# A change to a kernel

A Trainium2 kernel in raw Bass. Each change is traced through the code before it is run; then its result is given, and at the end why.

## The inputs

From the reference program:

~~~python
D_MODEL = 1024
BATCH = 1
SEQ = 1024
DEPTH = 1
DEC_BATCH = 1
DEC_SEQ = 64
PAST_LEN = 256
CHUNK = 64
N_META = 16
D_CONV = D_MODEL // 2
CONV_WIDTH = 3
RET_HEADS = 4
RET_HEAD_DIM = 128
D_RET = RET_HEADS * RET_HEAD_DIM
D_MIX = D_CONV + D_RET
D_FF = 4 * D_MODEL
ROPE_BASE = 10000.0
NORM_EPS = 1e-6
GN_EPS = 1e-5
D_IN = 3 * D_CONV + 4 * D_RET
IN_SPLITS = (D_CONV, 2 * D_CONV, 3 * D_CONV, 3 * D_CONV + D_RET, 3 * D_CONV + 2 * D_RET, 3 * D_CONV + 3 * D_RET)
kernel_name = "hymba_shortconv_retnet_stream_step"
_drawn_inputs = setup_inputs
def setup_inputs(seed: int = 0) -> dict:
    key = jax.random.key(seed)
    ks = jax.random.split(key, 14)
    f32 = jnp.float32
    return {
        "x_prompt": jax.random.normal(ks[0], (BATCH, SEQ, D_MODEL), f32),
        "x_sample": jax.random.normal(ks[1], (DEC_BATCH, DEC_SEQ, D_MODEL), f32),
        "state_conv": jax.random.normal(ks[2], (DEPTH, DEC_BATCH, CONV_WIDTH - 1, D_CONV), f32),
        "state_ret": 0.5 * jax.random.normal(ks[3], (DEPTH, DEC_BATCH, RET_HEADS, RET_HEAD_DIM, RET_HEAD_DIM), f32),
        "meta_tokens": jax.random.normal(ks[4], (N_META, D_MODEL), f32),
        "norm_mix_w": 1.0 + 0.02 * jax.random.normal(ks[5], (DEPTH, D_MODEL), f32),
        "w_in": jax.random.normal(ks[6], (DEPTH, D_MODEL, D_IN), f32) * D_MODEL ** -0.5,
        "conv_w": jax.random.normal(ks[7], (DEPTH, CONV_WIDTH, D_CONV), f32) * CONV_WIDTH ** -0.5,
        "ret_gn_w": 1.0 + 0.02 * jax.random.normal(ks[8], (DEPTH, D_RET), f32),
        "w_out": jax.random.normal(ks[9], (DEPTH, D_MIX, D_MODEL), f32) * D_MIX ** -0.5,
        "norm_ffn_w": 1.0 + 0.02 * jax.random.normal(ks[10], (DEPTH, D_MODEL), f32),
        "w_up": jax.random.normal(ks[11], (DEPTH, D_MODEL, D_FF), f32) * D_MODEL ** -0.5,
        "w_down": jax.random.normal(ks[12], (DEPTH, D_FF, D_MODEL), f32) * D_FF ** -0.5,
        "norm_final_w": 1.0 + 0.02 * jax.random.normal(ks[13], (D_MODEL,), f32),
    }
def setup_inputs(seed=0):
    import zlib
    import numpy as np
    out = dict(_drawn_inputs(seed))
    spreads = {}
    factors = {'ret_gn_w': 21.857, 'norm_ffn_w': 10.561, 'norm_final_w': 20.413, 'state_conv': 5.04}
    for name, (base, spread) in spreads.items():
        noise = np.random.default_rng([zlib.crc32(name.encode()), seed]).standard_normal(out[name].shape)
        drawn = base * np.exp(spread * noise) if base else spread * noise
        out[name] = __import__('jax').numpy.asarray(drawn.astype(out[name].dtype))
    for name, factor in factors.items():
        out[name] = (out[name] * factor).astype(out[name].dtype)
    return out
~~~

## The kernel

This version passes the check below. Parts that the changes do not touch are left out, as marked.

~~~python
from contextlib import ExitStack
import numpy as np
import concourse.bass as bass
from concourse import mybir
F32 = mybir.dt.float32
F32R = mybir.dt.float32r
ALU = mybir.AluOpType
ACT = mybir.ActivationFunctionType
P = 128
D = 1024
SEQ = 1024
SAMPLE = 64
PAST = 256
META = 16
DC = 512
HEADS = 4
HD = 128
FF = 4 * D
# ... lines 19 to 21 left out
KT = D // P
TX = META + SEQ + SAMPLE
TY = SEQ + SAMPLE
TP = TY + SAMPLE
TILES = (TY + P - 1) // P
XTILES = (TX + P - 1) // P
BLK = 368
CGX = [(0, 368), (368, 368), (736, 368)]
CGQ = [(0, 368), (368, 368), (736, 352)]
CGC = [(0, 368), (368, 368), (736, 354)]
META_AT = [META - 2, META - 1, *range(META - 2)]
CGY = [(0, 368), (368, 368), (736, 352)]
CONV = [(0, SEQ, META - 2), (SEQ, SAMPLE, META + SEQ)]
# ... lines 35 to 42 stand in the diff
AFTER = {(1, 2): "kC", (1, 3): "UC", (1, 4): "kA", (1, 5): "UA", (2, 2): "sC", (2, 3): "sA", (2, 4): "oC", (2, 5): "oA",
         (3, 0): "kB", (3, 1): "UB", (3, 2): "tC", (3, 3): "tA", (3, 4): "sB", (4, 1): "oB", (4, 5): "tB"}
NS = len(STEPS)
BY_ACT = ["kC", "kA", "kB"]
BY_DVE = [s for s in STEPS if s not in BY_ACT]
# ... lines 48 to 60 left out
D_OF = {"B11": P1, "B21": P2, "T2": P6, "T1": P5, "T3": P7, "T4": P4, "B22": P3}
# ... lines 62 to 72 left out
SUMS = ["T1", "T3", "T2", "T4"]
# ... lines 74 to 78 left out
def constants():
# ... lines 80 to 87 left out
    scale = HD ** -0.5
    for h in range(HEADS):
        lg = np.log(1.0 - 2.0 ** (-5.0 - h))
        head[h, :, :P] = np.where(j[None, :] >= j[:, None], np.exp(-(j[:, None] + 1) * lg), 0.0) * scale
        head[h, :, C_KDEC] = np.exp((P - 1 - j) * lg) * scale
        head[h, SAMPLE:SAMPLE + META, C_KMETA] = np.exp((META - 1 - np.array(META_AT)) * lg) * scale
        head[h, :SAMPLE, C_KSAMP] = np.exp((SAMPLE - 1 - j[:SAMPLE]) * lg) * scale
# ... lines 95 to 99 left out
def build(nc, x_prompt, x_sample, state_conv, state_ret, meta_tokens, norm_mix_w, w_in, conv_w, ret_gn_w,
# ... lines 101 to 103 left out
    with ctx:
        base = (nc.sbuf_base + 31) // 32 * 32
        place = {"at": base}
        def region(size):
            at = place["at"]
            place["at"] = at + (size + 31) // 32 * 32
            return at
        def sb(name, shape, at, dt=F32):
            return nc.alloc_sbuf_tensor_at(name, shape, dt, offset=at)
        r1 = region(2 * KT * TX * 4)
        hn_hi = sb("hn_hi", [P, KT, TX], r1, F32R)
        hn_lo = sb("hn_lo", [P, KT, TX], r1 + KT * TX * 4, F32R)
        wo_hi = sb("wo_hi", [P, KT, D], r1, F32R)
        wo_lo = sb("wo_lo", [P, KT, D], r1 + KT * TX * 4, F32R)
# ... lines 118 to 135 left out
        assert at1 + 2048 <= r1 + 2 * KT * TX * 4
        r2 = region(KT * (TP + TY) * 4)
        v_all = sb("v_all", [P, HEADS, TILES, HD], r2)
        xr = sb("xr", [P, 4, D], r2 + HEADS * TP * 4)
        wv_hi = sb("wv_hi", [P, KT, 512], r2 + KT * TP * 4, F32R)
        wv_lo = sb("wv_lo", [P, KT, 512], r2 + KT * TP * 4 + KT * 2048, F32R)
        wv_raw = sb("wv_raw", [P, KT, 512], r2 + KT * TP * 4 + KT * 2048)
        mid_hi = sb("mid_hi", [P, KT, TP], r2, F32R)
        mid_lo = sb("mid_lo", [P, KT, TY], r2 + KT * TP * 4, F32R)
        ws_hi = sb("ws_hi", [P, 2, 4, P], region(4096), F32R)
        ws_lo = sb("ws_lo", [P, 2, 4, P], region(4096), F32R)
# ... lines 147 to 152 stand in the diff
        kdC = sb("kdC", [P, 2, HD], r_norm + 2048)
        s_in = sb("s_in", [P, HD], r_norm + 3072)
        s_new = sb("s_new", [P, HD], r_norm + 3584)
        ident = sb("ident", [P, P], region(512))
        bn = sb("bn", [P, 4, 6], region(96))
        mv = sb("mv", [P, 2], region(8))
        gs = sb("gs", [P, 3, 4], region(48))
# ... lines 160 to 165 stand in the diff
        y = sb("y", [P, TY], region(TY * 4))
        cos_t = sb("cos_t", [P, TX], region(TX * 4))
        sin_t = sb("sin_t", [P, TX], region(TX * 4))
        qT = sb("qT", [P, SEQ + P], region((SEQ + P) * 4))
        kT = sb("kT", [P, SEQ + P], region((SEQ + P) * 4))
        vg = sb("vg", [P, TY], region(TY * 4))
        sm = sb("sm", [P, 4, P], region(2048))
        on = sb("on", [P, 4, HD], region(2048))
        st = sb("st", [P, 5, HD], region(2560))
        smC = sb("smC", [P, P], region(512))
        onC = sb("onC", [P, HD], region(512))
        rot = sb("rot", [P, BLK], region(BLK * 4))
        hc = sb("hc", [P, NCONST], region(NCONST * 4))
        gnw = sb("gnw", [P, 1], region(4))
        cw = sb("cw", [P, 3], region(12))
        hist = sb("hist", [P, 2], region(8))
        end2 = place["at"]
        place["at"] = r3
        h = sb("h", [P, TILES, D], region(TILES * D * 4))
        r_hw = region(2 * D * 4)
        hw = sb("hw", [P, 2, D], r_hw)
        dr = sb("dr", [P, 2, 2, 512], r_hw)
        r_tmp1 = region(2048)
# ... lines 189 to 193 left out
        ps = [ctx.enter_context(nc.psum_tensor(f"ps{n}", [P, 512], F32)) for n in range(8)]
        def T1(t):
            return (1, 4) if t == 2 else [(2, 5), (6, 7)][t % 2]
        RET = [6, 7]
        def sem(name):
            return ctx.enter_context(nc.semaphore(name))
        eps_ready = sem("eps_ready")
# ... lines 201 to 206 stand in the diff
        wv_lo_pool = sem("wv_lo_pool")
        v_done = sem("v_done")
        v_taken = sem("v_taken")
        act_step = sem("act_step")
        const_in = sem("const_in")
        rope_in = sem("rope_in")
        x_in = [sem(f"x_in{n}") for n in range(4)]
        ss_ready = sem("ss_ready")
        sd_ready = sem("sd_ready")
        xn_ready = sem("xn_ready")
        xt_done = sem("xt_done")
        hn_hi_ready = sem("hn_hi_ready")
        hn_ready = sem("hn_ready")
        raw_in = [sem(f"raw_in{n}") for n in range(4)]
        w_hi = sem("w_hi")
        w_split = sem("w_split")
# ... lines 223 to 299 left out
        for t in range(XTILES):
            seen[t % 4] += 16 * len(x_rows(t))
            X_COUNT.append(seen[t % 4])
        def n_step(name):
            return STEPS.index(name) + 1
        def n_act(name):
            return BY_ACT.index(name) + 1
        def n_dve(name):
            return BY_DVE.index(name) + 1
        H_OUT = HALVES * HEADS
        H_FFN = H_OUT + 2 * KT
        FFN_ORDER = [("up", 1, 0), ("up", 1, 1), ("next", 0, 0), ("next", 0, 1)]
        NF = len(FFN_ORDER)
        def ffn_half(kind, a, half):
            return H_FFN + 2 + FFN_ORDER.index((kind, a, half)) if (kind, a) != ("up", 0) else H_FFN + half
# ... lines 315 to 320 left out
        D_HI = ["B11", "T1", "B21", "T3", "B22", "T2", "T4"]
        D_LO = ["B11", "T1", "B21", "B22", "T4", "T2", "T3"]
# ... lines 323 to 327 left out
        def n_prod(p, q):
            return ORDER.index((p, q)) + 2
        N_SAMPLE = ORDER.index("sample") + 2
        def n_dve_add(p, q):
            return DVE_ADDS.index((p, q)) + 1
        def n_copy(p, q):
            return COPIES.index((p, q)) + 1
        SAMPLE_BANKS = [7, 6]
        def bank_of(p, q):
            return ps[(BANK1 if p in IN_BANK1 else BANK2)[q]]
# ... lines 338 to 354 left out
        def set_of(un):
            return (un + 1) % 2 * 3
        block = ctx.enter_context(nc.Block())
        @block.sync
# ... lines 359 to 365 stand in the diff
                off = UNITS[n // 2][1] + i * P
                s = n % 2
                sp.dma_start(raw[:, s, :].rearrange("p (k c) -> p k c", k=4),
                             w_in_t[:, 4 * (n % 2):4 * (n % 2) + 4, bass.ds(off, P)]).then_inc(raw_in[s], 16)
            def load_wv(k):
                sp.dma_start(wv_raw[:, k, :], w_in_t[:, k, V_OFF:V_OFF + 512]).then_inc(wv_in[k], 16)
            def iteration(i, first):
                for n in range(HALVES):
                    if not (first and n < 2):
                        sp.wait_ge(w_split, i * HALVES + n - 1)
# ... lines 376 to 383 left out
                    if n == 7:
                        sp.wait_ge(ret_dve, i * len(BY_DVE) + n_dve("UC"))
                        sp.dma_start(new_ret_sample[0, 0, bass.ds(i, 1), :, :].rearrange("a p c -> p (a c)"), s_new[:, :]).then_inc(s_new_out, 16)
                    if n == 10:
# ... lines 388 to 394 stand in the diff
            load_x(1)
            for k in range(4, KT):
                load_wv(k)
            load_x(2)
            load_x(3)
            load_in(0, 0)
            load_in(0, 1)
            for t in range(4, XTILES):
                load_x(t)
# ... lines 404 to 410 stand in the diff
            def load_out(m):
                s, _ = raw_slot(H_OUT + m)
                if m >= 2:
                    sp.wait_ge(w_split, H_OUT + m - 3)
                k, nh = KORDER[m // 2], m % 2
                sp.dma_start(raw[:, s, :], w_out_t[:, k, nh * 512:nh * 512 + 512]).then_inc(raw_in[s], 16)
            for m in range(2 * KT):
# ... lines 418 to 422 left out
            sp.dma_start(normw[:, :], norm_ffn_w[0:1, :].broadcast_to([P, D])).then_inc(normw_in, 16)
# ... lines 424 to 432 left out
            def load_ffn(g, kind, a, half, n, extra):
                s, _ = raw_slot(n)
                sp.wait_ge(w_split, n - 3 + extra)
                col = (g * 2 + a + (2 if kind == "next" else 0)) * P
                sp.dma_start(raw[:, s, :].rearrange("p (k c) -> p k c", k=4),
# ... lines 438 to 463 left out
            sp.dma_start(normw[:, :], norm_final_w.rearrange("(a n) -> a n", a=1).broadcast_to([P, D])).then_inc(normw_in, 16)
            for p, t in enumerate(FIN):
# ... lines 466 to 476 left out
        def _(act):
            def split_in(i, n):
                s = n % 2
                act.wait_ge(raw_in[s], 16 * (i * NU + n // 2 + 1))
                if n >= 2 and s == 0:
# ... lines 482 to 488 stand in the diff
                if t >= 1:
                    act.wait_ge(ss_ready, t)
                act.activation(junk[0:n, :], xr[0:n, t % 4, :], ACT.Square, accum_out=small[0:n, t % 4, 0:1]).then_inc(ss_ready, 1)
                act.wait_ge(ss_ready, t + 1)
                act.activation(small[0:n, t % 4, 1:2], small[0:n, t % 4, 0:1], ACT.Sqrt, scale=1.0 / D,
# ... lines 494 to 507 stand in the diff
                if t == XTILES - 1:
                    act.wait_ge(pad_ready, 1)
                act.activation(v_all[0:n, :, t, :], ps[t % 2 * 3][0:n, :].rearrange("p (a c) -> p a c", a=HEADS),
                               ACT.Copy).then_inc(v_taken, 1)
# ... lines 512 to 526 stand in the diff
            root(3)
            hi_parts(2)
            hi_parts(3)
            root(4)
            take_v(1)
            for t in range(2, XTILES):
                if t + 2 < XTILES:
                    hi_parts(t + 2)
                if t + 3 < XTILES:
# ... lines 536 to 540 left out
            def take_unit(i, uname, j):
                un = [x[0] for x in UNITS].index(uname)
                act.wait_ge(proj_done, i * 3 * NU + 3 * un + j + 1)
                col, n = UNITS[un][2][j]
                bank = ps[set_of(un) + j]
# ... lines 546 to 549 left out
                elif j < 2:
                    act.activation(u[:, META + col:META + col + n], bank[:, 0:n], ACT.Copy).then_inc(proj_act, 1)
                else:
                    m = SEQ - col
                    act.activation(u[:, META + col:META + SEQ], bank[:, 0:m], ACT.Copy)
                    act.activation(u[:, META + SEQ + 2:TX + 2], bank[:, m:m + SAMPLE], ACT.Copy)
                    act.activation(u[:, META - 2:META], bank[:, m + SAMPLE:n], ACT.Copy).then_inc(proj_act, 1)
            def take_step(i, name):
                bank = ps[RET[STEPS.index(name) % 2]]
                if name in BY_ACT:
                    act.wait_ge(ret_done, i * NS + n_step(name))
                if name == "kC":
                    act.wait_ge(head_in, 16 * 5 * (i + 1))
                    act.activation(kdC[SAMPLE:SAMPLE + META, 0, :], bank[SAMPLE:SAMPLE + META, 0:HD], ACT.Copy,
                                   scale=hc[SAMPLE:SAMPLE + META, C_KMETA:C_KMETA + 1])
                    act.activation(kdC[0:SAMPLE, 1, :], bank[0:SAMPLE, 0:HD], ACT.Copy,
                                   scale=hc[0:SAMPLE, C_KSAMP:C_KSAMP + 1]).then_inc(ret_act, 1)
                elif name in ("kA", "kB"):
                    act.activation(kd[:, :, :], bank[:, :].rearrange("p (c e) -> p c e", c=4), ACT.Copy,
                                   scale=hc[:, C_KDEC:C_KDEC + 1]).then_inc(ret_act, 1)
                elif name in ("oC", "oA", "oB"):
                    w, n = (1, SAMPLE) if name == "oC" else (4, P)
                    act.wait_ge(var_ready, i * 3 + ["oC", "oA", "oB"].index(name) + 1)
                    act.activation(small[0:n, 1, 0:w], small[0:n, 0, 0:w], ACT.Sqrt).then_inc(gsd_ready, 1)
                elif name in ("tC", "tA", "tB"):
                    act.wait_ge(ret_dve, i * len(BY_DVE) + n_dve(name))
                    col, n = {"tC": (SEQ, SAMPLE), "tA": (0, 512), "tB": (512, 512)}[name]
                    src = onC[:, 0:SAMPLE] if name == "tC" else on[:, :, :].rearrange("p c e -> p (c e)")
                    act.activation(mid_hi[:, bass.ds(i + 4, 1), col:col + n].rearrange("p a c -> p (a c)"), src, ACT.Copy).then_inc(mix_hi_ready, 1)
            def tap0(i):
                act.wait_ge(proj_dve, NX + i * 12 + 9)
                act.wait_ge(head_in, 16 * 5 * (i + 1))
                act.activation(u[:, META + SEQ:META + SEQ + 2], hist[:, :], ACT.Copy).then_inc(act_step, 1)
                act.wait_ge(act_step, i + 1)
                for a, w, s in CONV:
                    last = act.activation(y[:, a:a + w], u[:, s:s + w], ACT.Copy, scale=cw[:, 0:1])
                last.then_inc(tap0_ready, 1)
            def conv_hi(i, j):
                act.wait_ge(proj_dve, NX + i * 12 + 9 + j + 1)
                col, n = CGQ[j]
                act.activation(mid_hi[:, bass.ds(i, 1), col:col + n].rearrange("p a c -> p (a c)"),
                               y[:, col:col + n], ACT.Copy).then_inc(mix_hi_ready, 1)
            def split_out(m):
                s, before = raw_slot(H_OUT + m)
                act.wait_ge(raw_in[s], 16 * (before + 1))
                act.activation(wo_hi[:, m // 2, m % 2 * 512:m % 2 * 512 + 512], raw[:, s, :], ACT.Copy).then_inc(w_hi, 1)
            def iteration(i, last):
                for un in range(NU):
                    for b in range(6):
# ... lines 599 to 608 left out
                            tap0(i)
                        if last and un == NU - 1 and b in (3, 4):
                            if b == 3:
                                act.wait_ge(w_used, NU * HEADS)
                            split_out(2 * b - 6)
# ... lines 614 to 620 stand in the diff
            for m in range(4, 2 * KT):
                if m == 8:
                    act.wait_ge(proj_done, 3 * NU * HEADS)
                split_out(m)
            def ht_hi(p):
# ... lines 626 to 628 left out
                for b in range(2):
                    act.activation(mid_hi[:, 4 * b:4 * b + 4, t * P:t * P + n],
                                   ps[HT_PAIRS[p % 2][b]][:, 0:4 * n].rearrange("p (k c) -> p k c", k=4),
                                   ACT.Copy).then_inc(ht_hi_ready, 1)
            def rms(p):
# ... lines 634 to 642 left out
                act.activation(fin[0:n, t, 2:3], fin[0:n, t, 0:1], ACT.Identity, scale=1.0 / D, bias=eps[0:n, :]).then_inc(ms2_ready, 1)
                act.wait_ge(ms2_ready, 3 * p + 3)
                act.activation(fin[0:n, t, 3:4], fin[0:n, t, 1:2], ACT.Sqrt, scale=1.0 / D, bias=fin[0:n, t, 2:3]).then_inc(sd2_ready, 1)
            def split_ffn(g, kind, a, half):
# ... lines 647 to 649 left out
                act.activation(ws_hi[:, half], raw[:, s, :].rearrange("p (k c) -> p k c", k=4), ACT.Copy).then_inc(w_hi, 1)
# ... lines 651 to 663 left out
            def d_hi(g, name):
                if name in DR:
                    act.wait_ge(dr_in[DR[name]], 16 * g + 16)
                else:
                    act.wait_ge(d_sum, 4 * g + SUMS.index(name) + 1)
                act.activation(do_hi[:, d_slot(name), :], d_source(name), ACT.Copy).then_inc(d_hi_ready, 1)
            def relu(g, a, j):
                col, w = CGY[j]
                act.wait_ge(up_done, 6 * g + 3 * a + UP_ORDER[a].index(j) + 1)
                act.activation(fr[:, a, col:col + w], ps[a * 3 + j][:, 0:w], ACT.Relu).then_inc(relu_done, 1)
            def square(g, a, j):
                col, w = CGY[j]
                act.wait_ge(relu_done, 6 * g + 3 * a + UP_ORDER[a].index(j) + 1)
                act.activation(fr[:, a, col:col + w], fr[:, a, col:col + w], ACT.Square).then_inc(fr_ready, 1)
            def f_hi(g, name):
# ... lines 679 to 683 left out
                dst = sf[:, ["f1", "f2", "f12"].index(name), 0:SAMPLE] if name in ("f1", "f2", "f12") else fo_hi[:, f_slot(name), :]
                act.activation(dst, f_source(name), ACT.Copy).then_inc(f_hi_ready, 1)
            def copy_out(g, p, q):
                k = COPIES.index((p, q))
                act.wait_ge(prod_done, NPROD * g + n_prod(p, q))
                act.wait_ge(pool_add, NCOPY * g + k + 1)
                act.activation(tmp(k), bank_of(p, q)[:, :], ACT.Copy).then_inc(act_copy, 1)
# ... lines 691 to 696 left out
            def group(g, first):
# ... lines 698 to 707 left out
                else:
                    d_hi(g, "B11")
                    d_hi(g, "T1")
# ... lines 711 to 739 left out
                act.wait_ge(f_ready, NF_PARTS * g + F_LO.index("f1") + 2)
                act.activation(sf[:, 3, :], sf[:, 0, :].bitcast(F32), ACT.Copy, scale=-1.0).then_inc(neg_ready, 1)
# ... lines 742 to 754 left out
            def fold(nh):
                act.activation([tmp0, tmp1][nh][0:SAMPLE, :], h[SAMPLE:P, TILES - 1, nh * 512:nh * 512 + 512],
                               ACT.Copy).then_inc(fold_in, 1)
            def fin_source(p, nh):
                t = FIN[p]
                return h[0:SAMPLE, t, nh * 512:nh * 512 + 512] if t == TILES - 1 else ps[FIN_PAIRS[p % 4][nh]][:, :]
            def final_root(p):
# ... lines 762 to 768 left out
                act.activation(fin[0:n, t, 2:3], fin[0:n, t, 0:1], ACT.Identity, scale=1.0 / D, bias=eps[0:n, :]).then_inc(fin_step, 1)
# ... lines 770 to 772 left out
                act.activation(fin[0:n, t, 3:4], fin[0:n, t, 1:2], ACT.Sqrt, scale=1.0 / D, bias=fin[0:n, t, 2:3]).then_inc(fin_sd, 1)
            def final_scale(p):
# ... lines 775 to 779 left out
                act.activation(hw[0:n, p % 2, 512:1024], fin_source(p, 1), ACT.Copy, scale=fin[0:n, t, 0:1]).then_inc(y_scaled, 1)
# ... lines 781 to 818 left out
        def _(dve):
# ... lines 820 to 824 left out
            def mean_square(src, n, slot):
                dve.bn_stats(bn[0:n, 0, :], src[:, 0:512])
                link(dve.bn_stats(bn[0:n, 1, :], src[:, 512:1024]))
                link(dve.bn_aggr(mv[0:n, :], bn[0:n, 0:2, :]))
                link(dve.scalar_tensor_tensor(small[0:n, slot, 0:1], mv[0:n, 0:1], mv[0:n, 0:1], mv[0:n, 1:2], ALU.mult, ALU.add))
                return dve.tensor_scalar(small[0:n, slot, 0:1], small[0:n, slot, 0:1], EPS, None, ALU.add)
# ... lines 831 to 838 stand in the diff
            dve.sem_inc(neg_ready, 1)
            dve.sem_inc(pool_add, 4)
            dve.sem_inc(s_new_out, 1)
            dve.sem_inc(s_end_out, 1)
            dve.memset(eps[:, :], EPS).then_inc(eps_ready, 1)
            dve.memset(on[:, :, :], 0.0).then_inc(warm_ready, 1)
            def normed(t):
# ... lines 846 to 864 stand in the diff
                dve.tensor_tensor(dst[:, at:at + n], bank[:, 0:n], cos_t[:, col:col + n], ALU.mult)
                dve.wait_ge(proj_dve, before)
# ... lines 867 to 874 stand in the diff
            wv_lo_part(2)
# ... lines 876 to 881 stand in the diff
            lo_parts(2)
            lo_parts(3)
            normed(4)
            for t in range(4, XTILES):
                lo_parts(t)
                if t + 1 < XTILES:
# ... lines 888 to 891 left out
            def mix_lo(k, dst, at, src, col, n):
                hi = mid_hi[:, bass.ds(k, 1), col:col + n].rearrange("p a c -> p (a c)").bitcast(F32)
                return dve.tensor_tensor(dst[:, bass.ds(k, 1), at:at + n].rearrange("p a c -> p (a c)"), src, hi, ALU.subtract)
            def take_unit(i, uname, j):
                un = names.index(uname)
                dve.wait_ge(proj_done, i * 3 * NU + 3 * un + j + 1)
                bank = ps[set_of(un) + j]
# ... lines 899 to 903 left out
                elif uname == "c":
                    dve.wait_ge(proj_act, i * 6 + 3 + j + 1)
                    m = min(n, SEQ - col)
                    ins = dve.tensor_tensor(u[:, META + col:META + col + m], bank[:, 0:m], u[:, META + col:META + col + m], ALU.mult)
                    if m < n:
                        dve.tensor_tensor(u[:, META + SEQ + 2:TX + 2], bank[:, m:m + SAMPLE], u[:, META + SEQ + 2:TX + 2], ALU.mult)
                        ins = dve.tensor_tensor(u[:, META - 2:META], bank[:, m + SAMPLE:n], u[:, META - 2:META], ALU.mult)
                    ins.then_inc(proj_dve, 1)
                else:
                    a = col
                    dve.tensor_tensor(y[:, a:a + n], bank[:, 0:n], y[:, a:a + n], ALU.mult).then_inc(proj_dve, 1)
# ... lines 915 to 920 left out
            def conv(i):
# ... lines 922 to 924 left out
                for tap in (1, 2):
                    for a, w, s in CONV:
                        ins = dve.scalar_tensor_tensor(y[:, a:a + w], u[:, s + tap:s + tap + w], cw[:, tap:tap + 1],
                                                       y[:, a:a + w], ALU.mult, ALU.add)
                    link(ins)
            def take_step(i, name):
                bank = ps[RET[STEPS.index(name) % 2]]
                dve.wait_ge(ret_done, i * NS + n_step(name))
                if name == "UC":
# ... lines 934 to 936 left out
                    dve.scalar_tensor_tensor(s_new[:, :], s_in[:, :], hc[:, C_G64:C_G64 + 1], bank[:, HD:2 * HD],
                                             ALU.mult, ALU.add).then_inc(ret_dve, 1)
                elif name in ("UA", "UB"):
# ... lines 940 to 942 left out
                    for c in range(c0, c0 + 4):
                        ins = dve.scalar_tensor_tensor(st[:, (c + 1) % 5, :], st[:, c % 5, :], hc[:, C_G128:C_G128 + 1],
                                                       bank[:, (c - c0) * HD:(c - c0 + 1) * HD], ALU.mult, ALU.add)
# ... lines 946 to 948 left out
                elif name == "sC":
                    dve.tensor_tensor(smC[0:SAMPLE, 0:SAMPLE], bank[0:SAMPLE, 0:SAMPLE], hc[0:SAMPLE, 0:SAMPLE], ALU.mult).then_inc(ret_dve, 1)
                elif name in ("sA", "sB"):
                    mask = hc[:, 0:P].rearrange("p (a j) -> p a j", a=1).broadcast_to([P, 4, P])
                    dve.tensor_tensor(sm[:, :, :], bank[:, :].rearrange("p (c j) -> p c j", c=4), mask, ALU.mult).then_inc(ret_dve, 1)
                elif name in ("oC", "oA", "oB"):
# ... lines 955 to 961 left out
                    dve.tensor_tensor(diff, m_even, m_odd, ALU.subtract)
                    link(dve.tensor_tensor(tot, s_even, s_odd, ALU.add))
                    dve.tensor_scalar(mean, mean, 0.5, None, ALU.mult)
                    link(dve.scalar_tensor_tensor(diff, diff, 0.25, diff, ALU.mult, ALU.mult))
                    link(dve.scalar_tensor_tensor(tot, tot, 1.0 / HD, diff, ALU.mult, ALU.add))
                    ins = dve.tensor_scalar(small[0:n, 0, 0:w], tot, hc[0:n, C_C2:C_C2 + 1], GN_EPS, ALU.mult, ALU.add)
                    ins.then_inc(var_ready, 1)
                    dve.wait_ge(gsd_ready, i * 3 + ["oC", "oA", "oB"].index(name) + 1)
                    link(dve.reciprocal(small[0:n, 2, 0:w], small[0:n, 1, 0:w]))
                    link(dve.tensor_scalar(small[0:n, 3, 0:w], small[0:n, 2, 0:w], hc[0:n, C_C:C_C + 1], None, ALU.mult))
# ... lines 972 to 976 left out
                elif name in ("tC", "tA", "tB"):
# ... lines 978 to 980 left out
                    dve.scalar_tensor_tensor(og, bank[:, 0:n], gnw[:, 0:1], vg[:, col:col + n],
                                             ALU.mult, ALU.mult).then_inc(ret_dve, 1)
                    dve.wait_ge(mix_hi_ready, i * 6 + MIX_PARTS.index(name) + 1)
                    dst, at = (mid_hi, TY) if name == "tC" else (mid_lo, col)
                    mix_lo(i + 4, dst, at, og, col, n).then_inc(mix_ready, 1)
            def split_out(m):
                dve.wait_ge(w_hi, H_OUT + m + 1)
                s, _ = raw_slot(H_OUT + m)
                sl = (slice(None), m // 2, slice(m % 2 * 512, m % 2 * 512 + 512))
                dve.tensor_tensor(wo_lo[sl], raw[:, s, :], wo_hi[sl].bitcast(F32), ALU.subtract).then_inc(w_split, 1)
# ... lines 991 to 1017 left out
            def residual(p):
# ... lines 1019 to 1030 left out
                for nh in range(2):
                    sl = slice(nh * 512, nh * 512 + 512)
# ... lines 1033 to 1037 left out
            def normed_ffn(p):
# ... lines 1039 to 1046 left out
                dve.scalar_tensor_tensor(hw[0:n, p % 2, :], h[0:n, t, :], fin[0:n, t, 0:1], normw[0:n, :],
                                         ALU.mult, ALU.mult).then_inc(hw_ready, 1)
            def ht_lo(p):
                t = OUT_TILES[p]
                n = rows(t)
                for b in range(2):
                    dve.wait_ge(ht_hi_ready, 2 * p + b + 1)
                    sl = (slice(None), slice(4 * b, 4 * b + 4), slice(t * P, t * P + n))
# ... lines 1055 to 1057 left out
            def split_ffn(g, kind, a, half):
                n = ffn_half(kind, a, half)
                s, _ = raw_slot(n)
                dve.wait_ge(w_hi, n + 1 + g * NF)
                dve.tensor_tensor(ws_lo[:, half], raw[:, s, :].rearrange("p (k c) -> p k c", k=4),
                                  ws_hi[:, half].bitcast(F32), ALU.subtract).then_inc(w_split, 1)
# ... lines 1064 to 1081 left out
            def d_low(g, name, parts):
                dve.wait_ge(d_hi_ready, ND_PARTS * g + (D_HI if parts is D_LO else parts).index(name) + 1)
                if name in ("T1", "T2"):
                    dve.wait_ge(d_sum, 4 * g + SUMS.index("T2" if name == "T1" else "T4") + 1)
                i = d_slot(name)
                dve.tensor_tensor(do_lo[:, i, :], d_source(name), do_hi[:, i, :].bitcast(F32), ALU.subtract).then_inc(d_ready, 1)
            def f_low(g, name, parts):
                dve.wait_ge(f_hi_ready, NF_PARTS * g + parts.index(name) + 1)
                if name in ("f1", "f2", "f12"):
                    i = ["f1", "f2", "f12"].index(name)
                    dve.tensor_tensor(sf[:, i, SAMPLE:P], f_source(name), sf[:, i, 0:SAMPLE].bitcast(F32),
                                      ALU.subtract).then_inc(f_ready, 1)
                else:
                    i = f_slot(name)
                    dve.tensor_tensor(fo_lo[:, i, :], f_source(name), fo_hi[:, i, :].bitcast(F32), ALU.subtract).then_inc(f_ready, 1)
# ... lines 1097 to 1106 left out
            def group(g):
# ... lines 1108 to 1127 left out
                dve.tensor_tensor(fr[:, 0, 512:1024], fo_raw[:, P5, :], fr[:, 0, 0:512], ALU.subtract).then_inc(f_sum_dve, 1)
# ... lines 1129 to 1158 left out
            def final_add(g, p):
                t = FIN[p]
                for nh in range(2):
                    sl = slice(nh * 512, nh * 512 + 512)
                    bank = ps[FIN_PAIRS[p % 4][nh]]
                    dve.wait_ge(prod_done, NPROD * g + 2 * p + nh + 2)
                    if t == TILES - 1:
                        link(dve.tensor_tensor(h[0:SAMPLE, t, sl], bank[0:SAMPLE, :], h[0:SAMPLE, t, sl], ALU.add))
                        dve.tensor_tensor(h[0:SAMPLE, t, sl], bank[SAMPLE:P, :], h[0:SAMPLE, t, sl], ALU.add).then_inc(fin_add, 1)
                    else:
                        dve.tensor_tensor(bank[:, :], bank[:, :], h[:, t, sl], ALU.add).then_inc(fin_add, 1)
            def final_norm(p):
# ... lines 1171 to 1177 left out
                for nh in range(1 if p < FIN_POOL else 2):
                    sl = slice(nh * 512, nh * 512 + 512)
                    src = h[0:n, t, sl] if t == TILES - 1 else ps[FIN_PAIRS[p % 4][nh]][:, :]
                    dve.scalar_tensor_tensor(hw[0:n, p % 2, sl], src, fin[0:n, t, 0:1], normw[0:n, sl],
                                             ALU.mult, ALU.mult).then_inc(y_high if nh else y_low, 1)
            def last_group(g):
# ... lines 1184 to 1189 left out
                for nh in range(2):
                    sl = slice(nh * 512, nh * 512 + 512)
                    dve.wait_ge(fold_in, nh + 1)
                    dve.wait_ge(samp_add, 2 * g)
                    dve.tensor_tensor(h[0:SAMPLE, TILES - 1, sl], [tmp0, tmp1][nh][0:SAMPLE, :], h[0:SAMPLE, TILES - 1, sl],
# ... lines 1195 to 1210 left out
        def _(pool):
            def add(g, p, q):
                k = COPIES.index((p, q))
# ... lines 1214 to 1217 left out
            def group(g):
# ... lines 1219 to 1222 left out
                t1, t2, t3, t4 = (do_raw[:, D_OF[name], :] for name in ("T1", "T2", "T3", "T4"))
                pool.tensor_tensor(t1, b12, b11, ALU.subtract).then_inc(d_sum, 1)
                pool.tensor_tensor(t3, b22, b12, ALU.subtract).then_inc(d_sum, 1)
                pool.wait_ge(d_sum, 4 * g + 1)
                pool.tensor_tensor(t2, b22, t1, ALU.subtract).then_inc(d_sum, 1)
                pool.wait_ge(d_sum, 4 * g + 3)
                pool.tensor_tensor(t4, b21, t2, ALU.subtract).then_inc(d_sum, 1)
                pool.wait_ge(fr_ready, 6 * g + 3)
                pool.tensor_tensor(fo_raw[:, P7, :], fr[:, 0, 0:512], fr[:, 0, 512:1024], ALU.subtract).then_inc(f_sum_pool, 1)
                pool.wait_ge(fr_ready, 6 * g + 6)
                pool.wait_ge(f_sum_dve, 3 * g + 3)
                pool.tensor_tensor(fo_raw[:, P3, :], fr[:, 1, 0:512], fr[:, 0, 512:1024], ALU.subtract).then_inc(f_sum_pool, 1)
# ... lines 1235 to 1238 left out
                add(g, P3, 0)
                add(g, P3, 1)
                add(g, P3, 2)
                add(g, P3, 3)
# ... lines 1243 to 1254 stand in the diff
            pool.wait_ge(normw_in, 32)
            for p in range(FIN_POOL):
                n = rows(FIN[p])
                pool.wait_ge(y_scaled, p + 1)
                pool.tensor_tensor(hw[0:n, p % 2, 512:1024], hw[0:n, p % 2, 512:1024], normw[0:n, 512:1024],
                                   ALU.mult).then_inc(y_pool, 1)
        @block.tensor
        def _(pe):
# ... lines 1263 to 1266 left out
            def passes_sample(out, a_hi_lo, b_hi, b_lo, start, stop):
                pe.matmul(out, a_hi_lo, b_hi, start=start, stop=False)
                return pe.matmul(out, a_hi_lo, b_lo, start=False, stop=stop)
            def transposed_x(t):
# ... lines 1271 to 1284 stand in the diff
                for k in ks:
                    if t == 0:
# ... lines 1287 to 1306 stand in the diff
            transposed_x(3)
            v_part(1, range(6, KT))
            for t in range(2, XTILES):
                v_part(t, range(0, 6))
                if t + 2 < XTILES:
                    transposed_x(t + 2)
                v_part(t, range(6, KT))
            pe.wait_ge(v_taken, XTILES - 1)
            names = [x[0] for x in UNITS]
            def bank_free(i, un, j):
# ... lines 1317 to 1319 left out
                elif name == "q":
                    if j == 0:
                        pe.wait_ge(v_taken, XTILES)
# ... lines 1323 to 1331 left out
            def step(i, name):
                s = STEPS.index(name)
                out = ps[RET[s % 2]]
# ... lines 1335 to 1342 left out
                if name in ("kA", "kB"):
                    for c in range(4):
                        at = (c0 + c) * P
                        last = pe.transpose(out[:, c * P:(c + 1) * P], kT[:, at:at + P], ident[:, :])
                elif name == "kC":
                    pe.wait_ge(proj_dve, NX + i * 12 + 3)
                    last = pe.transpose(out[:, 0:HD], kT[:, SEQ:SEQ + P], ident[:, :])
# ... lines 1350 to 1364 left out
                elif name == "oC":
# ... lines 1366 to 1368 left out
                    last = pe.matmul(out[:, 0:HD], smC[:, :], v(TILES - 1), start=False, stop=True)
# ... lines 1370 to 1375 left out
                elif name == "tC":
                    last = pe.transpose(out[:, 0:P], onC[:, :], ident[:, :])
                else:
                    pe.wait_ge(ret_dve, i * len(BY_DVE) + n_dve("oA" if name == "tA" else "oB"))
                    for c in range(4):
                        last = pe.transpose(out[:, c * P:(c + 1) * P], on[:, c, :], ident[:, :])
                last.then_inc(ret_done, 1)
            def iteration(i):
                for un in range(NU):
                    groups = UNITS[un][2]
                    for half in range(2):
                        n = 2 * un + half
                        pe.wait_ge(w_split, i * HALVES + n + 1)
                        for j, (col, w) in enumerate(groups):
                            if half == 0:
                                bank_free(i, un, j)
                            out = ps[set_of(un) + j][:, 0:w]
                            for k in range(4):
                                kk = 4 * half + k
                                last = passes(out, ws_hi[:, n % 2, k, :], ws_lo[:, n % 2, k, :],
                                              hn_hi[:, kk, col:col + w], hn_lo[:, kk, col:col + w],
                                              start=kk == 0, stop=kk == KT - 1)
# ... lines 1398 to 1407 left out
            def out_part(p, i, k):
                t = OUT_TILES[p]
                for nh in range(2):
                    sl = slice(nh * 512, nh * 512 + 512)
# ... lines 1412 to 1432 left out
            for i, k in enumerate(KORDER):
                pe.wait_ge(w_split, H_OUT + 2 * i + 2)
# ... lines 1435 to 1456 left out
            def up(g, first):
                for a in range(2):
# ... lines 1459 to 1461 left out
                    for half, j in order:
                        col, w = CGY[j]
                        if j == UP_ORDER[a][0]:
                            pe.wait_ge(w_split, ffn_half("up", a, half) + 1 + g * NF)
# ... lines 1466 to 1474 left out
                        for k in range(4):
                            kk = 4 * half + k
# ... lines 1477 to 1485 left out
            def product(g, p, q, first):
                if q == 0:
                    name = {i: x for x, i in F_OF.items()}[p]
                    pe.wait_ge(f_ready, NF_PARTS * g + F_LO.index(name) + 2)
                    name = {i: x for x, i in D_OF.items()}[p]
                    pe.wait_ge(d_ready, ND_PARTS * g + D_LO.index(name) + 1)
# ... lines 1492 to 1496 left out
                elif p == P2:
                    if q > 0:
                        pe.wait_ge(relu_done, 6 * g + 3 + UP_ORDER[1].index(q - 1) + 1)
# ... lines 1500 to 1514 left out
            def sample(g):
                pe.wait_ge(f_ready, NF_PARTS * g + F_LO.index("f12") + 2)
# ... lines 1517 to 1533 left out
            def final_tile(g, p, t):
# ... lines 1535 to 1543 left out
                parts = [("f1", "f2")] if t == TILES - 1 else [("A11", "A12") if t < 4 else ("A21", "A22")]
                for nh in range(2):
                    out = ps[FIN_PAIRS[p % 4][nh]][:, :]
                    for k, name in enumerate(parts[0]):
                        if nh == 0:
                            pe.wait_ge(f_ready, NF_PARTS * g + F_LO_END.index(name) + 2)
                        block_b = [["B11", "B12"], ["B21", "B22"]][k][nh]
                        pe.wait_ge(d_ready, ND_PARTS * g + D_END.index(block_b) + 1)
# ... lines 1552 to 1581 left out
~~~

## The check

Each version is built for the chip and then run in the instruction-level simulator with its race detector on. The run must end, and the outputs must be finite and agree with the reference within bounds. A version can fail by a data race, a semaphore race, a deadlock, NaN or inf, wrong values, a read of memory that it has not written, or a refusal by the build. The simulator fills memory that was never written with NaN and refuses most reads of bytes that still belong to an earlier tile.

## Change 1, to the kernel above

~~~diff
--- before.py
+++ after.py
@@ -35,8 +35,8 @@
 UNITS = [("k", 3 * DC + DC, CGX), ("q", 3 * DC, CGQ), ("g", 3 * DC + 3 * DC, CGQ),
          ("xt", 0, CGC), ("c", 2 * DC, CGC), ("b", DC, CGQ)]
 V_OFF = 3 * DC + 2 * DC
-WV_DVE = [0, 1, 2, 4, 6]
-WV_POOL = [3, 5, 7]
+WV_DVE = [0, 1, 2, 4, 6, 7]
+WV_POOL = [3, 5]
 NU = len(UNITS)
 HALVES = 2 * NU
 STEPS = ["kC", "UC", "kA", "UA", "sC", "sA", "oC", "oA", "kB", "UB", "tC", "tA", "sB", "oB", "tB"]
@@ -147,6 +147,7 @@
         raw = sb("raw", [P, 4, 512], region(8192))
         r_norm = region(4096)
         normw = sb("normw", [P, D], r_norm)
+        norm_row = sb("norm_row", [KT, P], r_norm)
         tmp2 = sb("tmp2", [P, 512], r_norm)
         tmp3 = sb("tmp3", [P, 512], r_norm + 2048)
         kd = sb("kd", [P, 4, HD], r_norm)
@@ -160,6 +161,7 @@
         small = sb("small", [P, 4, 4], region(64))
         fin = sb("fin", [P, TILES, 4], region(TILES * 16))
         eps = sb("eps", [P, 1], region(4))
+        norm_col = sb("norm_col", [P, KT], region(KT * 4))
         r3 = place["at"]
         u = sb("u", [P, TX + 2], region((TX + 2) * 4))
         junk = sb("junk", [P, D], r3)
@@ -201,6 +203,9 @@
         warm_ready = sem("warm_ready")
         pad_ready = sem("pad_ready")
         row_in = sem("row_in")
+        row_done = sem("row_done")
+        col_ready = sem("col_ready")
+        wv_pool_hi = sem("wv_pool_hi")
         wv_in = [sem(f"wv_in{n}") for n in range(KT)]
         wv_hi_ready = sem("wv_hi_ready")
         wv_lo_dve = sem("wv_lo_dve")
@@ -359,7 +364,7 @@
         def _(sp):
             def load_x(t):
                 if t >= 4:
-                    sp.wait_ge(xt_done, t - 3)
+                    sp.wait_ge(xt_done, 2 * (t - 3))
                 for src, at, n in x_rows(t):
                     sp.dma_start(xr[at:at + n, t % 4, :], src).then_inc(x_in[t % 4], 16)
             def load_in(i, n):
@@ -388,7 +393,7 @@
                         sp.wait_ge(ret_dve, i * len(BY_DVE) + n_dve("UB"))
                         sp.dma_start(new_ret_prompt[0, 0, bass.ds(i, 1), :, :].rearrange("a p c -> p (a c)"), st[:, 8 % 5, :]).then_inc(s_end_out, 16)
             load_x(0)
-            sp.dma_start(normw[:, :], norm_mix_w[0:1, :].broadcast_to([P, D])).then_inc(row_in, 16)
+            sp.dma_start(norm_row[:, :], norm_mix_w[0, :].rearrange("(k p) -> k p", k=KT)).then_inc(row_in, 16)
             sp.dma_start(ident[:, :], c_ident).then_inc(const_in, 16)
             for k in range(4):
                 load_wv(k)
@@ -404,7 +409,6 @@
                 if t == 5:
                     sp.dma_start(cos_t[:, :], c_cos).then_inc(rope_in, 16)
                     sp.dma_start(sin_t[:, :], c_sin).then_inc(rope_in, 16)
-            sp.wait_ge(xn_ready, XTILES)
             iteration(0, True)
             with sp.Fori(1, HEADS) as i:
                 iteration(i, False)
@@ -482,7 +486,10 @@
                     act.wait_ge(w_used, i * NU + n // 2)
                 elif n >= 2:
                     act.wait_ge(proj_done, i * 3 * NU + 3 * (n // 2))
-                act.activation(ws_hi[:, s], raw[:, s, :].rearrange("p (k c) -> p k c", k=4), ACT.Copy).then_inc(w_hi, 1)
+                for k in range(4):
+                    kk = 4 * s + k
+                    last = act.activation(ws_hi[:, s, k, :], raw[:, s, k * P:(k + 1) * P], ACT.Copy, scale=norm_col[:, kk:kk + 1])
+                last.then_inc(w_hi, 1)
             def root(t):
                 n = xrows(t)
                 act.wait_ge(x_in[t % 4], X_COUNT[t])
@@ -494,14 +501,14 @@
                                bias=eps[0:n, :]).then_inc(sd_ready, 1)
             def hi_parts(t):
                 n = xrows(t)
-                act.wait_ge(xt_done, t + 1)
                 for b in range(2):
+                    act.wait_ge(xt_done, 2 * t + b + 1)
                     act.activation(hn_hi[:, 4 * b:4 * b + 4, t * P:t * P + n],
                                    ps[T1(t)[b]][:, 0:4 * n].rearrange("p (k c) -> p k c", k=4),
                                    ACT.Copy).then_inc(hn_hi_ready, 1)
             def wv_hi_part(k):
                 act.wait_ge(wv_in[k], 16)
-                act.activation(wv_hi[:, k, :], wv_raw[:, k, :], ACT.Copy).then_inc(wv_hi_ready, 1)
+                act.activation(wv_hi[:, k, :], wv_raw[:, k, :], ACT.Copy, scale=norm_col[:, k:k + 1]).then_inc(wv_hi_ready, 1)
             def take_v(t):
                 n = xrows(t)
                 act.wait_ge(v_done, t + 1)
@@ -512,15 +519,15 @@
             act.wait_ge(eps_ready, 1)
             act.activation(small[:, 3, 3:4], eps[:, :], ACT.Sqrt)
             root(0)
+            act.wait_ge(col_ready, 1)
             wv_hi_part(0)
             wv_hi_part(1)
             hi_parts(0)
             wv_hi_part(2)
-            wv_hi_part(3)
             wv_hi_part(4)
             root(1)
-            for k in range(5, KT):
-                wv_hi_part(k)
+            wv_hi_part(6)
+            wv_hi_part(7)
             hi_parts(1)
             root(2)
             take_v(0)
@@ -614,7 +621,6 @@
                             split_out(2 * b - 5)
                 if not last:
                     split_in(i, HALVES + 1)
-            act.wait_ge(pad_ready, 2)
             with act.Fori(0, HEADS - 1) as i:
                 iteration(i, False)
             iteration(HEADS - 1, True)
@@ -831,8 +837,11 @@
             def split_in(i, n):
                 dve.wait_ge(w_hi, i * HALVES + n + 1)
                 s = n % 2
-                dve.tensor_tensor(ws_lo[:, s], raw[:, s, :].rearrange("p (k c) -> p k c", k=4),
-                                  ws_hi[:, s].bitcast(F32), ALU.subtract).then_inc(w_split, 1)
+                for k in range(4):
+                    kk = 4 * s + k
+                    last = dve.scalar_tensor_tensor(ws_lo[:, s, k, :], raw[:, s, k * P:(k + 1) * P], norm_col[:, kk:kk + 1],
+                                                    ws_hi[:, s, k, :].bitcast(F32), ALU.mult, ALU.subtract)
+                last.then_inc(w_split, 1)
             dve.sem_inc(proj_dve, NX)
             dve.sem_inc(prod_done, 1)
             dve.sem_inc(f_ready, 1)
@@ -846,19 +855,18 @@
                 n = xrows(t)
                 dve.wait_ge(sd_ready, t + 1)
                 link(dve.reciprocal(small[0:n, t % 4, 2:3], small[0:n, t % 4, 1:2]))
-                dve.scalar_tensor_tensor(xr[0:n, t % 4, :], xr[0:n, t % 4, :], small[0:n, t % 4, 2:3], normw[0:n, :],
-                                         ALU.mult, ALU.mult).then_inc(xn_ready, 1)
+                dve.tensor_scalar(xr[0:n, t % 4, :], xr[0:n, t % 4, :], small[0:n, t % 4, 2:3], None, ALU.mult).then_inc(xn_ready, 1)
             def lo_parts(t):
                 n = xrows(t)
                 for b in range(2):
                     dve.wait_ge(hn_hi_ready, 2 * t + b + 1)
                     sl = (slice(None), slice(4 * b, 4 * b + 4), slice(t * P, t * P + n))
-                    last = dve.tensor_tensor(hn_lo[sl], ps[T1(t)[b]][:, 0:4 * n].rearrange("p (k c) -> p k c", k=4),
-                                             hn_hi[sl].bitcast(F32), ALU.subtract)
-                last.then_inc(hn_ready, 1)
+                    dve.tensor_tensor(hn_lo[sl], ps[T1(t)[b]][:, 0:4 * n].rearrange("p (k c) -> p k c", k=4),
+                                      hn_hi[sl].bitcast(F32), ALU.subtract).then_inc(hn_ready, 1)
             def wv_lo_part(k):
-                dve.wait_ge(wv_hi_ready, k + 1)
-                dve.tensor_tensor(wv_lo[:, k, :], wv_raw[:, k, :], wv_hi[:, k, :].bitcast(F32), ALU.subtract).then_inc(wv_lo_dve, 1)
+                dve.wait_ge(wv_hi_ready, WV_DVE.index(k) + 1)
+                dve.scalar_tensor_tensor(wv_lo[:, k, :], wv_raw[:, k, :], norm_col[:, k:k + 1], wv_hi[:, k, :].bitcast(F32),
+                                         ALU.mult, ALU.subtract).then_inc(wv_lo_dve, 1)
             link(dve.memset(onC[:, :], 0.0))
             names = [x[0] for x in UNITS]
             def rotary(dst, bank, col, n, at, before):
@@ -867,8 +875,10 @@
                 dve.tensor_tensor(rot[0:64, 0:n], bank[64:128, 0:n], sin_t[0:64, col:col + n], ALU.mult)
                 link(dve.tensor_tensor(rot[64:128, 0:n], bank[0:64, 0:n], sin_t[64:128, col:col + n], ALU.mult))
                 return dve.tensor_tensor(dst[:, at:at + n], dst[:, at:at + n], rot[:, 0:n], ALU.add)
-            dve.wait_ge(row_in, 16)
+            dve.wait_ge(row_done, 1)
+            dve.tensor_copy(norm_col[:, :], ps[1][:, 0:KT]).then_inc(col_ready, 1)
             normed(0)
+            dve.wait_ge(col_ready, 1)
             wv_lo_part(0)
             wv_lo_part(1)
             lo_parts(0)
@@ -876,6 +886,7 @@
             wv_lo_part(4)
             normed(1)
             wv_lo_part(6)
+            wv_lo_part(7)
             lo_parts(1)
             normed(2)
             normed(3)
@@ -1243,12 +1254,15 @@
             pool.memset(v_all[:, :, TILES - 1, :], 0.0)
             pool.memset(kT[:, TX:SEQ + P], 0.0)
             pool.memset(qT[:, TY:SEQ + P], 0.0)
-            pool.memset(smC[:, :], 0.0).then_inc(pad_ready, 1)
-            for k in WV_POOL:
-                pool.wait_ge(wv_hi_ready, k + 1)
-                pool.tensor_tensor(wv_lo[:, k, :], wv_raw[:, k, :], wv_hi[:, k, :].bitcast(F32), ALU.subtract).then_inc(wv_lo_pool, 1)
-            pool.wait_ge(xn_ready, XTILES)
+            pool.memset(smC[:, :], 0.0)
             pool.memset(kdC[:, :, :], 0.0).then_inc(pad_ready, 1)
+            pool.wait_ge(col_ready, 1)
+            for x, k in enumerate(WV_POOL):
+                pool.wait_ge(wv_in[k], 16)
+                pool.tensor_scalar(wv_hi[:, k, :], wv_raw[:, k, :], norm_col[:, k:k + 1], None, ALU.mult).then_inc(wv_pool_hi, 1)
+                pool.wait_ge(wv_pool_hi, x + 1)
+                pool.scalar_tensor_tensor(wv_lo[:, k, :], wv_raw[:, k, :], norm_col[:, k:k + 1], wv_hi[:, k, :].bitcast(F32),
+                                          ALU.mult, ALU.subtract).then_inc(wv_lo_pool, 1)
             pool.wait_ge(ht_ready, TILES)
             with pool.Fori(0, G_LAST) as g:
                 group(g)
@@ -1271,14 +1285,14 @@
                 n = xrows(t)
                 pe.wait_ge(xn_ready, t + 1)
                 if t >= 3:
-                    pe.wait_ge(hn_ready, t - 1)
+                    pe.wait_ge(hn_ready, 2 * (t - 1))
                 for k in range(KT):
                     last = pe.transpose(ps[T1(t)[k // 4]][:, k % 4 * n:k % 4 * n + n],
                                         xr[0:n, t % 4, k * P:(k + 1) * P], ident[0:n, 0:n])
-                last.then_inc(xt_done, 1)
-            def keep_warm(times):
-                for n in range(times):
-                    pe.matmul(ps[0][:, :], on[:, 0, :], on[:, :, :].rearrange("p c e -> p (c e)"), start=True, stop=True)
+                    if k % 4 == 3:
+                        last.then_inc(xt_done, 1)
+            def keep_warm(parts):
+                pe.matmul(ps[0][:, 0:parts * P], on[:, 0, :], on[:, 0:parts, :].rearrange("p c e -> p (c e)"), start=True, stop=True)
             def v_part(t, ks):
                 n = xrows(t)
                 out = ps[t % 2 * 3][0:n, :]
@@ -1287,20 +1301,24 @@
                         pe.wait_ge(wv_lo_pool, WV_POOL.index(k) + 1) if k in WV_POOL else pe.wait_ge(wv_lo_dve, WV_DVE.index(k) + 1)
                     elif k == 0 and t >= 2:
                         pe.wait_ge(v_taken, t - 1)
-                    if k == 0:
-                        pe.wait_ge(hn_ready, t + 1)
+                    if k % 4 == 0:
+                        pe.wait_ge(hn_ready, 2 * t + k // 4 + 1)
                     last = passes(out, hn_hi[:, k, t * P:t * P + n], hn_lo[:, k, t * P:t * P + n], wv_hi[:, k, :], wv_lo[:, k, :],
                                   start=k == 0, stop=k == KT - 1)
                 if k == KT - 1:
                     last.then_inc(v_done, 1)
             pe.wait_ge(warm_ready, 1)
-            keep_warm(5)
+            keep_warm(4)
+            keep_warm(2)
             pe.wait_ge(const_in, 16)
+            pe.wait_ge(row_in, 16)
+            pe.transpose(ps[1][:, 0:KT], norm_row[:, :], ident[0:KT, 0:KT]).then_inc(row_done, 1)
+            keep_warm(4)
             transposed_x(0)
             keep_warm(2)
-            v_part(0, range(0, 5))
+            v_part(0, range(0, 6))
             transposed_x(1)
-            v_part(0, range(5, KT))
+            v_part(0, range(6, KT))
             v_part(1, range(0, 3))
             transposed_x(2)
             v_part(1, range(3, 6))
~~~

### Trace

1. The hunks, in order.
 - `WV_DVE`/`WV_POOL`: chunk 7 moves to DVE.
 - `norm_row` [8,128] at `r_norm`; `norm_col` [128,8] in 32 new bytes; semaphores `row_done`, `col_ready`, `wv_pool_hi`.
 - SP: `load_x` waits on twice the count; the weight loads as 8 rows; `xn_ready` wait removed.
 - ACT: `split_in` and `wv_hi_part` scale by `norm_col`; `hi_parts` waits per bank; the prologue is reordered; `pad_ready` 2 wait removed.
 - DVE: `split_in`, `wv_lo_part`, `normed`, `lo_parts` and the prologue change.
 - Pool: `kdC` memset moves up; Pool makes `wv_hi` for 3 and 5.
 - PE: two increments per tile, resized `keep_warm`, row transpose into `ps[1]`, finer `hn_ready` waits, first split at 6.

2. Who writes `norm_row` and `norm_col`? SP loads w[128k+p] to row k, column p, and raises `row_in` to 16. PE waits `const_in` 16 and `row_in` 16, then transposes [8,128] against `ident[0:8,0:8]` into `ps[1][:, 0:8]`, giving [128,8] on all partitions. DVE waits `row_done` 1, copies to `norm_col`, raises `col_ready`. ACT waits it before `wv_hi_part(0)`, DVE before `wv_lo_part(0)`, Pool before its loop. Every first reader is covered. PE needs only the earlier `warm_ready` memset from DVE, so there is no cycle.

3. Can PE overwrite `ps[1]` during the DVE copy? Between them PE writes `ps[0]` (`keep_warm`, `v_part(0)`), banks 2 and 5 (tile 0), 6 and 7 (tile 1), and 3 (`v_part(1)`). The first reuse of bank 1 is `transposed_x(2)`, behind `xn_ready` 3; that increment comes from `normed(2)`, behind DVE's own `col_ready` wait. Ordered.

4. Aliases at `r_norm`. `norm_row` holds bytes 0..511 on 8 partitions. `kdC` is at 2048..3071, `s_in` at 3072, `s_new` at 3584. Removing the two `xn_ready` waits lets the `kdC` memset run early, but neither it nor the head loads land on `norm_row`. `kd` covers 0..2047; ACT writes it at `kA`, after its `col_ready` wait, hence after the transpose. The old full-width `normw` of this phase is no longer read: `normed` uses `tensor_scalar` without it. The head load lines are left out; the named targets `hc`, `gnw`, `cw`, `hist`, `s_in` lie outside `xr`, `junk` (4096 bytes inside the 4424 of `u`) and the `wv` areas.

5. `pad_ready` now reaches only 1, after the `kdC` memset, last of the Pool memsets. Does a waiter for 2 remain? The printed one is removed. ACT waits 1 at `take_v(XTILES - 1)`, before every `kC` copy into `kdC`. PE waits `v_taken` XTILES at unit q, so its reads of `kT` and `smC` follow. The Trainium skill's GPSIMD page says that cores drift between consecutive instructions; each memset stays within a core's own partitions, and completion of the last joins all eight cores.

6. Chunk counts. ACT order is 0, 1, 2, 4, 6, 7, making `wv_hi_ready` 1..6. DVE waits `WV_DVE.index(k) + 1`: 0→1, 1→2, 2→3, 4→4, 6→5, 7→6. DVE calls them in that order, so `wv_lo_dve` matches PE's waits. Pool does k=3 then 5: it waits `wv_in[k]`, writes `wv_hi`, waits `wv_pool_hi` 1 then 2, and writes `wv_lo`. PE waits `wv_lo_pool` 1 and 2, which also implies the Pool's hi halves. `wv_lo` shares bytes with `wv_raw`: each element is read and replaced at the same address after hi is complete. For DVE chunks ACT's read is ordered by `wv_hi_ready`.

7. Does the new prologue close a loop? PE: x0, V0 k 0..5, x1, V0 k 6..7, V1 k 0..2, x2. V0 needs DVE chunks 0, 1, 2, 4 and Pool 3, 5. DVE has those before `normed(1)`, with `lo_parts(0)` between; ACT supplies `hi_parts(0)` after chunks 0, 1, needing `xt_done` 1, 2 from x0. DVE then does `normed(1)` after `root(1)`, chunks 6, 7, `lo_parts(1)`; x1 needs only `xn_ready` 2. `hi_parts(1)` needs `xt_done` 3, 4. Each wait points to work issued earlier. SP's input loads reach tile 3 without a wait.

8. Doubled counts. Tile t raises `xt_done` at k=3 and k=7, values 2t+1 and 2t+2. ACT bank b waits 2t+b+1: at t=0, value 1 releases bank 2 while PE writes bank 5. A separate bank cannot collide by the Trainium skill's PSUM page. `load_x(4)` waits 2 (tile 0 fully read), `load_x(8)` waits 10, tile 4: the same slot. `transposed_x(3)` waits `hn_ready` 4, tiles 0 and 1, freeing banks 6, 7; t=4 waits 6, t=5 waits 8, covering tile 3; t=8 waits 14.

9. `v_part` waits at k=0 and k=4 for 2t+1 and 2t+2. Ranges 0..5; 0..2 and 3..5; later 0..5 all meet both, and k 6..7 follow on the same queue. For the last tile the values are 17 and 18. A left-out wait on `hn_ready` would still be behind these on PE.

10. Arithmetic. Row d of the input weight is multiplied by w[d] instead of the activation. `split_in` uses `kk = 4 * s + k`, matching `load_in`, which loads chunks from `4 * (n % 2)`. `raw[:, s, k*P:(k+1)*P]` has the old layout. ACT rounds the product, and DVE forms raw·w − hi. Both stages carry the same factor, once. The increment sits on the fourth instruction of one in-order engine, so `w_hi` and `w_split` still rise by one; DVE's read of `raw` ends before SP refills it.

11. Operands: `scale=` by a [P,1] column with Copy is legal on ACT. Pool's two operations read SBUF only, with fp32 pointer scalars. The Trainium skill does not list `scalar_tensor_tensor` for Pool, which leaves a small build risk. `keep_warm(4)` writes 512 columns, one bank; `keep_warm(2)` writes 256; `on` has been memset.

12. Space grows by 32 bytes. Regions up to `norm_col` sum to 163,808 bytes; `h`, `hw` and `r_tmp1` add 47,104, giving 210,912 plus base and left-out lines, against about 212,992. The total cannot be formed, so a narrow risk stays open.

13. Weighing: no fault was found. The riskiest new access is the reuse of `ps[1]` against DVE's copy, closed by `xn_ready` 3; next the early memset of `kdC`, closed by disjoint bytes and `pad_ready` 1. The forecast is a pass, with the build as remaining doubt.

Verdict before the run: it passes the check (chance of passing: 85 in 100).

### Result

The version was refused by the build.

~~~text
ValueError: I-2961: Engine Pool is invalid for TensorScalarPtr instruction. Must be DVE. A scalar_tensor_tensor runs only on the Vector engine (DVE), and the compiler refuses the program. Use nc.vector.scalar_tensor_tensor
  line 1597, in kernel: build(nc, *args)
  line 1221, in build: @block.gpsimd
  line 1264, in _: pool.scalar_tensor_tensor(wv_lo[:, k, :], wv_raw[:, k, :], norm_col[:, k:k + 1], wv_hi[:, k, :].bitcast(F32),
~~~

## Trying a fix

Step 11 named this as a build risk: I-2961 refuses Pool's `scalar_tensor_tensor` on `wv_lo`, and the message gives that form to DVE alone. Pool must form raw·w − hi for `WV_POOL` chunks with separate `tensor_scalar` and `tensor_tensor` operations. No other printed Pool line uses the refused form.

~~~diff
--- before.py
+++ after.py
@@ -1261,7 +1261,8 @@
                 pool.wait_ge(wv_in[k], 16)
                 pool.tensor_scalar(wv_hi[:, k, :], wv_raw[:, k, :], norm_col[:, k:k + 1], None, ALU.mult).then_inc(wv_pool_hi, 1)
-                pool.wait_ge(wv_pool_hi, x + 1)
-                pool.scalar_tensor_tensor(wv_lo[:, k, :], wv_raw[:, k, :], norm_col[:, k:k + 1], wv_hi[:, k, :].bitcast(F32),
-                                          ALU.mult, ALU.subtract).then_inc(wv_lo_pool, 1)
+                pool.wait_ge(wv_pool_hi, 2 * x + 1)
+                pool.tensor_scalar(wv_raw[:, k, :], wv_raw[:, k, :], norm_col[:, k:k + 1], None, ALU.mult).then_inc(wv_pool_hi, 1)
+                pool.wait_ge(wv_pool_hi, 2 * x + 2)
+                pool.tensor_tensor(wv_lo[:, k, :], wv_raw[:, k, :], wv_hi[:, k, :].bitcast(F32), ALU.subtract).then_inc(wv_lo_pool, 1)
             pool.wait_ge(ht_ready, TILES)
             with pool.Fori(0, G_LAST) as g:
~~~

The hi half is made first, then the raw chunk is scaled in place, then hi is subtracted. `wv_pool_hi` rises to 1 and 2 for chunk 3, and to 3 and 4 for chunk 5, so each wait covers the operation before it. Only Pool touches these raw chunks after loading, and no space is added. The `tensor_scalar` call stood before the refused line and was not named. What remains is a second fault hidden by the refusal. Chance of passing: 83 in 100.

The patched version passed the check.

The run confirms that the split form builds and gives values within bounds; the patched version was not run on a chip. The patch cures the fault for the check: no printed Pool line uses the fused operation. It gives up fusion on chunks 3 and 5, for one more Pool operation and wait each. "Pool must form raw·w − hi" is too strong: DVE could take these chunks with its own fused form.

## Why change 1 failed

The deciding rule comes from the build's message: `scalar_tensor_tensor` runs only on the Vector engine. Before the change the low part was `wv_raw - wv_hi`, a plain subtraction that Pool did with `pool.tensor_tensor`. Folding the norm weight into the weights added a multiplication, and Pool received the same fused form as DVE. Values, shapes and waits play no part.

On a chip. The build refuses this version, so no program exists and nothing reaches a chip.

The trace in hindsight. Step 11 reached the right line and left it at "a small build risk." It judged legality by memory and dtype, and never settled the engine for the opcode.

The printed code gave a warning. In the printed passing kernel every `scalar_tensor_tensor` is a `dve.` call, and Pool's printed compute is `tensor_tensor` and `memset`. The diff therefore brought in two opcodes that no printed Pool line had used. Only one was refused: the patched version keeps `pool.tensor_scalar` and passes. The pattern is thus a hint to weigh, and the rule itself is in the message.

Step 13's "no fault was found" and the 85 in 100 gave too little weight to a step that ended open. The space doubt of step 12 is settled by the patched version, which keeps `norm_row` and `norm_col` and adds no region. The sums 163,808 and 210,912 recount correctly, and so do the counts of steps 6, 8 and 9.

To carry over. When a change moves or rewrites work on Pool, check each new instruction's opcode against the engine as well as its operands' memory: replacing a `tensor_tensor` by a fused `scalar_tensor_tensor` is refused there, since by the build's message that instruction must be on DVE.
